# A change to a kernel

A Trainium2 kernel in raw Bass. Each change is traced through the code before it is run; then its result is given, and at the end why.

## The inputs

From the reference program:

~~~python
D_MODEL = 1024
BATCH = 1
SEQ = 256
DEPTH = 2
GRID_W = 64
MEM_LEN = 256
HEAD_DIM = 64
Q_BLOCK = 128
ROPE_THETA = 10000.0
LN_EPS = 1e-5
RMS_EPS = 1e-6
NA_HEADS = 4
NA_ROWS = 8
NA_COLS = 16
GQA_HEADS = 8
GQA_KV_HEADS = 2
GQA_GROUP = GQA_HEADS // GQA_KV_HEADS
MLA_HEADS = 4
MLA_Q_RANK = 256
MLA_KV_RANK = 128
MLA_NOPE = 64
MLA_ROPE = 32
MLA_V = 64
N_BRANCH = 3
A_WIDTH = NA_HEADS * HEAD_DIM
B_WIDTH = GQA_HEADS * HEAD_DIM
C_WIDTH = MLA_HEADS * MLA_V
IN_SPLITS = (A_WIDTH, A_WIDTH, A_WIDTH,
             B_WIDTH, GQA_KV_HEADS * HEAD_DIM, GQA_KV_HEADS * HEAD_DIM,
             MLA_Q_RANK, MLA_KV_RANK, MLA_ROPE,
             N_BRANCH * D_MODEL)
IN_COLS = sum(IN_SPLITS)
MEM_HEADS = 4
MEM_HEAD_DIM = D_MODEL // MEM_HEADS
D_FF = ((8 * D_MODEL // 3 + 127) // 128) * 128
N_EXPERTS = 8
TOP_K = 2
N_DENSE = (DEPTH + 1) // 2
N_MOE = DEPTH // 2
ALPHA = (2 * DEPTH) ** 0.25
BETA = (8 * DEPTH) ** -0.25
ATT_HEADS = D_MODEL // HEAD_DIM
MAX_REACH = 2048
def setup_inputs(seed=0):
    out = dict(first_inputs(seed))
    for name, value in second_inputs(seed + 1).items():
        if name != "x":
            out[name + "_2"] = value
    return out
def setup_inputs(seed=0):
    import zlib
    import numpy as np
    out = dict(_drawn_inputs(seed))
    spreads = {}
    factors = {'na_rpb': 2.83,
     'gqa_q_norm': 8.0,
     'gqa_k_norm': 8.0,
     'mla_q_norm': 4.377,
     'mla_kv_norm': 3.814,
     'ssm_a_re_2': 200.0,
     'ssm_glu_b_2': 8.0,
     'ssm_a_im_2': 30.76,
     'ssm_log_dt_2': 34.648,
     'ssm_b_re_2': 42.792,
     'ssm_b_im_2': 42.856,
     'ssm_c_re_2': 43.44,
     'ssm_c_im_2': 42.568}
    for name, (base, spread) in spreads.items():
        noise = np.random.default_rng([zlib.crc32(name.encode()), seed]).standard_normal(out[name].shape)
        drawn = base * np.exp(spread * noise) if base else spread * noise
        out[name] = jnp.asarray(drawn.astype(out[name].dtype))
    for name, factor in factors.items():
        out[name] = (out[name] * factor).astype(out[name].dtype)
    return out
~~~

## The kernel

This version passes the check below. Parts that the changes do not touch are left out, as marked.

~~~python
import itertools
from contextlib import ExitStack, contextmanager
import numpy as np
import concourse.bass as bass
from concourse import mybir
ALU = mybir.AluOpType
ACT = mybir.ActivationFunctionType
F32 = mybir.dt.float32
U32 = mybir.dt.uint32
AX = mybir.AxisListType
P = 128
T = 256
NT = T // P
D = 1024
KD = D // P
DEPTH = 2
GRID_W = 64
# ... lines 18 to 26 left out
D_FF = ((8 * D // 3 + 127) // 128) * 128
KF = D_FF // P
N_EXPERTS = 8
ALPHA = (2 * DEPTH) ** 0.25
Z_ORDER = (("b_q", 768, 512), ("b_k", 1280, 128), ("b_v", 1408, 128), ("c_dq", 1536, 256), ("c_dkv", 1792, 128),
           ("c_kr", 1920, 32), ("a_v", 512, 256), ("a_q", 0, 256), ("a_k", 256, 256), ("gates", 1952, 3 * D))
B_Q, B_K, B_V, C_DQ, C_DKV, C_KR, A_V, ZN = 0, 512, 640, 768, 1024, 1152, 1184, 1440
Z_WIDTHS = [512, 512, 416, 512] + [512] * 6
PAIRS_A, PAIRS_B, PAIRS_C = NA_HEADS // 2, GQA_HEADS // 2, MLA_HEADS // 2
PAIRS = PAIRS_A + PAIRS_B + PAIRS_C
# ... lines 37 to 52 left out
SLOT = 4096
NSLOT = 5
HID_CHUNKS = D_FF // 256
# ... lines 56 to 61 left out
FEW_DOWN = [4, 4, 4, 4, 4, 2]
# ... lines 63 to 83 left out
        self.eng, self.sems = eng, sems
# ... lines 85 to 89 left out
    def at(self, name, count):
        return self.sems(name), self.value(name, count)
    def next(self, name, k=1):
        self.seen[name] = self.seen.get(name, 0) + k
        return self.at(name, self.seen[name])
    def passed(self, name, k=1):
        self.seen[name] = self.seen.get(name, 0) + k
    @contextmanager
    def loop(self, n, per):
        before = dict(self.seen)
# ... lines 100 to 110 left out
    def __init__(self, name, n, views, filled="banks_filled", uses=0):
        self.name, self.n, self.views, self.filled = name, n, views, filled
        self.next, self.uses = 0, [uses] * n
        self.order = list(range(n))
    def emptied(self, b):
        return f"{self.name}{b}_emptied"
def program(nc, d, out, stop=None):
    ctx = ExitStack()
    with ctx:
        def sb(name, shape, dt=F32):
            return ctx.enter_context(nc.sbuf_tensor(name, shape, dt))
        sem_table = {}
        def sems(name):
            if name not in sem_table:
                sem_table[name] = ctx.enter_context(nc.semaphore(name))
            return sem_table[name]
        weights = sb("weights", [P, NSLOT, SLOT])
        h = sb("h", [P, NT, D])
        hT = sb("hT", [P, KD, T])
        big_flat = sb("big", [P, NT * EVEN_IN])
        att = sb("att", [P, 6144])
# ... lines 132 to 138 left out
        stats = sb("stats", [P, NT, 2, 6])
# ... lines 140 to 198 left out
        d_kept = [prob[:, i, :, :].rearrange("p t n -> p (t n)") for i in range(2)]
# ... lines 200 to 236 left out
        e_yT = att[:, 4096:5120].rearrange("p (k t) -> p k t", t=T)
        e_sig = att[:, 5120:6144].rearrange("p (k t) -> p k t", t=T)
        window = att[:, 4096:6144].rearrange("p (g s t) -> p g s t", g=4, s=NT)
# ... lines 240 to 242 left out
        mem_tile_sums = [[big_flat[:, 4096 + 3072 * b + 1024 * i:5120 + 3072 * b + 1024 * i].rearrange("p (k n) -> p k n", n=256)
                          for i in range(3)] for b in range(2)]
# ... lines 245 to 250 stand in the diff
            (big_flat[:, 9216:10240], prob[:, :, :, :].rearrange("p b t n -> p (b t n)"),
             probT[:, :, :, :].rearrange("p b t n -> p (b t n)")))]
        do_tile_sums = [[v.rearrange("p (k n) -> p k n", n=256) for v in
                         (att[:, 4096:5120], att[:, 5120:6144], big_flat[:, 8192:9216])], odd_tile_sums[1]]
# ... lines 255 to 262 left out
        pair_mem = [ctx.enter_context(nc.psum_tensor(f"pair{i}", [P, NT, 512], F32)) for i in range(2)]
        bank_mem = [ctx.enter_context(nc.psum_tensor(f"bank{i}", [P, 512], F32)) for i in range(4)]
        pairs = Banks("pair", 2, pair_mem)
# ... lines 266 to 268 left out
        jobs, tiles_used = {}, [0]
        ended_in = {}
        block = ctx.enter_context(nc.Block())
        first_mem_tile = len(Z_WIDTHS) + 2 + 3 + 2
        first_ffn_tile = first_mem_tile + 4 + 4
# ... lines 274 to 290 left out
        def _(pe):
# ... lines 292 to 295 left out
            slot_owed = [None]
            filling = [None]
            def mm(o, lhsT, rhs, **flags):
                ins = pe.matmul(o, lhsT, rhs, **flags)
                if slot_owed[0] is not None:
                    ins.then_inc(sems(slot_owed[0]), 1)
                    slot_owed[0] = None
                return ins
            def mm_t(o, src, identity):
                return mm(o, src, identity, is_transpose=True, start=True, stop=True)
            def begin(ring, name, late=False, b=None):
                if b is None:
                    b = ring.order[ring.next % len(ring.order)]
                    ring.next += 1
                if ring.uses[b]:
                    pe.wait_ge(*L.at(ring.emptied(b), ring.uses[b]))
                ring.uses[b] += 1
                if not late:
                    filled[ring.filled] += 1
                jobs[name] = (ring, b, filled[ring.filled], ring.uses[b])
                return ring.views[b]
            def end_late(ins, name):
                ring, b, _, use = jobs[name]
                filled["banks_filled"] += 1
                jobs[name] = (ring, b, filled["banks_filled"], use)
                end(ins)
            def end(ins, ring=banks):
                ins.then_inc(sems(ring.filled), 1)
            def emptied(name):
                ring, b, _, use = jobs[name]
                return L.at(ring.emptied(b), use)
# ... lines 327 to 342 left out
            def next_tile():
                n = tiles_used[0]
                tiles_used[0] += 1
                s = n % NSLOT
                pe.wait_ge(*L.at(f"slot{s}_landed", 16 * (n // NSLOT + 1 + after_few[s])))
                return s
            def all_tile():
# ... lines 350 to 352 left out
                pe.wait_ge(*L.at(f"all{s}_landed", 16 * (n // NSLOT + 1)))
                return s
            def product(name, lhsT, k_tiles, widths, group):
                tiles = weight_tiles(k_tiles, widths, group)
                outs = []
                for c, k0, nk, w, _ in tiles:
                    s = next_tile()
                    n_out = -(-w // 512)
                    if k0 == 0:
                        outs = [begin(pairs, (name, c * n_out + i)) for i in range(n_out)]
# ... lines 363 to 373 left out
                    else:
                        ins.then_inc(sems(f"slot{s}_used"), 1)
            def entry(name, tname, src, widths, ready, in_halves=False):
                ahead, tiles, rows = {}, {}, set()
                for t, c in ((0, 0), (1, 0), (0, 1), (1, 1)) if in_halves else ((0, 0), (0, 1), (1, 0), (1, 1)):
                    if t not in rows:
                        rows.add(t)
                        pe.wait_ge(*L.next(ready))
# ... lines 382 to 396 left out
                    if t == 1:
                        end_late(ins, (name, c))
                        slot_owed[0] = f"slot{s}_used"
                for c in range(2, len(widths)):
                    s, w = next_tile(), widths[c]
                    o = begin(pairs, (name, c))
                    for t in range(NT):
                        for k in range(KD):
                            ins = mm(o[:, t, 0:w], hT_at(k, t), weights[:, s, k * w:(k + 1) * w],
# ... lines 406 to 428 stand in the diff
                    s = next_tile()
                    o = begin(pairs, (name, c), late=True)
                    for t in range(NT):
                        for k in range(nk):
                            ins = mm(o[:, t, 0:w], lhsT(k, t), weights[:, s, k * w:k * w + w],
# ... lines 434 to 452 left out
            def partial_product(outs, lhsT, nk, start, name=None):
                s = next_tile()
                for t in range(NT):
                    for k in range(nk):
                        ins = mm(outs[t], lhsT(k, t), weights[:, s, 512 * k:512 * k + 512],
                                 start=(start and k == 0), stop=(name is not None and k == nk - 1),
                                 skip_group_check=True)
                        if name is None and (t, k) == (NT - 1, nk - 1):
                            ins.then_inc(sems(f"slot{s}_used"), 1)
# ... lines 462 to 466 left out
            def hT_at(k, t):
                return hT[:, k, t * P:(t + 1) * P]
# ... lines 469 to 575 left out
            def mixer(l):
# ... lines 577 to 688 left out
                filling[0] = (name, PAIRS + 2)
                for _ in filler:
                    pass
# ... lines 692 to 700 stand in the diff
                pe.wait_ge(*L.next("mem_landed", 16))
                transpose_rows(("memT", l), lambda t, kk: memory[:, t, kk * P:(kk + 1) * P], KD)
# ... lines 703 to 711 left out
                pe.wait_ge(*emptied((("hT", "mem", l), 2)))
                seven_products(("qT", l, 0), hT_half, mem_sums, mem_tile_sums[1], first=True,
                               second=lambda: pe.wait_ge(*emptied((("hT", "mem", l), KD - 2))))
# ... lines 715 to 729 left out
            def dense_ffn(name, tname):
                assert tiles_used[0] == first_ffn_tile
                outs, tiles = [], []
# ... lines 733 to 754 left out
            def seven_products(name, half, sums, bufs, by_token=False, first=False, second=lambda: None):
# ... lines 756 to 760 left out
                t1, t2, t4 = bufs
# ... lines 762 to 796 left out
            def rows_accumulators(name):
                first, second = begin(pairs, (name, "A"), late=True), begin(pairs, (name, "B"), late=True)
                outs = {1: first[:, 0, :], 2: first[:, 1, :], 5: second[:, 0, :], 3: second[:, 1, :]}
                for i in (1, 2):
                    jobs[name, i] = jobs[name, "A"]
                for i in (5, 3):
                    jobs[name, i] = jobs[name, "B"]
# ... lines 804 to 827 stand in the diff
                slots = []
                def one(i, j, r):
                    v = weights[:, slots[j], 0:1024 * FEW_DOWN[j]].rearrange("p (r k n) -> p r k n", k=2, n=1024)
                    k = 2 * (sum(FEW_DOWN[:j]) // 2 + r)
                    a11, a12, a21, a22 = [hidT[:, k + x, t * P:(t + 1) * P] for t in range(NT) for x in range(2)]
                    s1, s2, s3, s4 = [d_tokens[j][:, x, r, :] for x in range(4)]
                    t1, t2, t4 = [t[:, r, :] for t in d_sums[j]]
                    tokens, block = {1: (a11, v[:, r, 0, 0:512]), 2: (a12, v[:, r, 1, 0:512]), 3: (s4, v[:, r, 1, 512:1024]),
# ... lines 836 to 848 left out
                for i in (1, 2, 6, 5, 3, 7, 4):
                    for j, r in rest:
                        if i == 1 and r == 0:
                            slots.append(next_tile())
                        if i == 6 and r == 0:
                            pe.wait_ge(*L.next("down_sums_ready"))
                        ins = one(i, j, r)
                        if i == 4 and r == FEW_DOWN[j] // 2 - 1 and j < len(FEW_DOWN) - 1:
# ... lines 857 to 862 stand in the diff
                        s = all_tile()
                        o = begin(all_pairs, (name, "up", c))
                        for t in range(NT):
                            for k in range(KD):
                                ins = mm(o[:, t, :], hT_at(k, t), weights[:, s, k * 512:(k + 1) * 512],
# ... lines 868 to 878 left out
                pe.wait_ge(*emptied((name, "hidT", HID_CHUNKS - 1)))
                pe.wait_ge(*emptied((name, "hidT", HID_CHUNKS - 2)))
                outs = [begin(all_pairs, (name, "down", i)) for i in range(2)]
                k0 = 0
                for g, nk in enumerate(DOWN_GROUPS):
# ... lines 884 to 892 left out
                    ins.then_inc(sems(f"all{s}_used"), 1)
                    k0 += nk
                pe.wait_ge(*L.at(f"all{s}_used", (all_tiles[0] - 1) // NSLOT + 2))
# ... lines 896 to 939 left out
            def few_tile(row, s):
                pe.wait_ge(*L.at(f"slot{s}_landed", 16 * (rounds[s] + few_count(row, s))))
            rounds = {}
            def few_group(g):
# ... lines 944 to 951 left out
                for c in range(HID_CHUNKS):
                    shared, owns = few_slots(first_row + c)
                    few_tile(first_row + c, shared)
                    for q, own in enumerate(owns):
# ... lines 956 to 958 left out
                        for k, j, ins in quads(o, lambda k: few_T[:, k, q * P:(q + 1) * P], KD, shared, own, 0, 512,
                                               first=SHARED if final else 0):
                            if final and (k, j) == (KD - 1, SHARED):
                                ins.then_inc(sems(f"slot{shared}_used"), 1)
                            if not final and (k, j) == (KD - 1, SHARED - 1):
                                ins.then_inc(sems(f"slot{own}_used"), 1)
# ... lines 965 to 971 left out
                outs = [[whole[q][:, i, :] for i in range(2)] for q in range(2)]
# ... lines 973 to 1259 left out
            def odd():
# ... lines 1261 to 1281 left out
                for c in range(2):
# ... lines 1283 to 1318 left out
                    else:
                        for i in (1, 2, 6, 5, 3, 7, 4):
                            for half in range(2):
# ... lines 1322 to 1326 left out
                                if i == 4 and half == 0:
                                    ins.then_inc(sems(f"slot{slots[half]}_used"), 1)
# ... lines 1329 to 1341 left out
            def filled(name):
                return L.at(jobs[name][0].filled, jobs[name][2])
            def bank(name):
                ring, b, _, _ = jobs[name]
                return ring.views[b], sems(ring.emptied(b))
            def emptied(name):
                ring, b, _, use = jobs[name]
                return L.at(ring.emptied(b), use)
# ... lines 1350 to 1353 left out
        def _(ve):
# ... lines 1355 to 1357 left out
            def link(ins):
                ins.then_inc(sems("vector_step"), 1)
                ve.wait_ge(*L.next("vector_step"))
# ... lines 1361 to 1382 left out
            def norm_slot():
                s = norms[0] % 2
                norms[0] += 1
                ve.wait_ge(*L.next(f"norm_par{s}_landed", 16))
                return norm_par[:, s, 0, :], norm_par[:, s, 1, :]
# ... lines 1388 to 1400 left out
            def row_norm(t, g, b):
                link(ve.bn_aggr(mv[:, t, :], stats[:, t, :, :]))
                begin_root(rstd[:, t, 0:1], LN_EPS, src=mv[:, t, 1:2])
                link(ve.scalar_tensor_tensor(h[:, t, :], h[:, t, :], mv[:, t, 0:1], g, ALU.subtract, ALU.mult))
                finish_root(rstd[:, t, 0:1])
                ve.scalar_tensor_tensor(h[:, t, :], h[:, t, :], rstd[:, t, 0:1], b, ALU.mult, ALU.add)\
                  .then_inc(sems("normed"), 1)
                L.passed("normed")
            def rows_normed():
                ve.wait_ge(*L.at("normed", L.seen["normed"]))
            def layer_norm():
                for t in range(NT):
                    ve.wait_ge(*L.next(f"x{t}_landed", 16))
# ... lines 1414 to 1422 left out
                ve.wait_ge(*filled((("hT", "mix", 0), 1, 1)))
# ... lines 1424 to 1430 left out
            def pre_row(t, g):
                rows_normed()
                row_stats(h, t)
                row_root(t)
# ... lines 1435 to 1457 stand in the diff
                ve.tensor_tensor(d1, x2, sin, ALU.mult)
                link(ve.tensor_tensor(d2, x2, cos, ALU.mult))
                ve.tensor_tensor(d1, t1, d1, ALU.subtract)
                return ve.tensor_tensor(d2, d2, t2, ALU.add).then_inc(sems(done), 1)
            def heads_max(name, i, scale):
# ... lines 1463 to 1468 left out
            def heads_scaled(name, m):
# ... lines 1470 to 1472 left out
                                 bc(rsum[:, m % 2, :], 2, [P, NT, T]), ALU.mult)\
                  .then_inc(sems("prob_ready"), 1)
# ... lines 1475 to 1480 stand in the diff
                sq = att[:, 2560:2560 + NT * 640].rearrange("p (t n w) -> p t n w", t=NT, w=HD)
                zb = zn[:, :, B_Q:B_Q + 640].rearrange("p t (n w) -> p t n w", w=HD)
# ... lines 1483 to 1547 left out
                def merge(branch, half):
# ... lines 1549 to 1557 left out
                    else:
# ... lines 1559 to 1561 left out
                        if branch == 2:
                            ins.then_inc(sems("merged"), 1)
                        else:
                            link(ins)
                for i in range(PAIRS + 2):
                    if i < PAIRS:
# ... lines 1568 to 1570 left out
                        if i < PAIRS_A:
                            for hh in range(2):
                                ve.wait_ge(*L.next(f"bias{hh}_landed", 16))
# ... lines 1574 to 1581 left out
                    if 1 <= i <= PAIRS:
# ... lines 1583 to 1588 left out
                        for hh in range(2):
                            for t in range(NT):
                                p = m_prob[m % 2][:, hh, t, :]
# ... lines 1592 to 1602 stand in the diff
                def tile(i):
                    return (base + i) % NSLOT, (base + i) // NSLOT + 1
                def summed(src):
                    sums_of_tokens(src, mem_sums).then_inc(sems("token_sums_ready"), 1)
                    L.passed("token_sums_ready")
# ... lines 1608 to 1614 left out
                crossed_tile(("kT", l, 1), mem_kept, lambda t, i: hv[:, 12 + 2 * i:14 + 2 * i, t * P:(t + 1) * P], ahead(2))
                crossed_tile(("v0", l), mem_kept, lambda t, i: memory[:, t, 256 * i:256 * i + 256], ahead(3))
                ve.wait_ge(*emptied((("hT", "mem", l), KD - 2)))
# ... lines 1618 to 1635 stand in the diff
                    link(ve.tensor_tensor(s1, a21, a22, ALU.add))
                    link(ve.tensor_tensor(s2, s1, a11, ALU.subtract))
                    ve.tensor_tensor(s3, a11, a21, ALU.subtract)
                    return ve.tensor_tensor(s4, a12, s2, ALU.subtract)
                def store(name, m):
# ... lines 1641 to 1643 left out
                    if m == MEM_HEADS - 1:
                        ins.then_inc(sems("xo_sums_ready"), 1)
# ... lines 1646 to 1666 stand in the diff
                ve.tensor_copy(logit[:, :, :], o[:, 0, 0:NT * 8].rearrange("p (t n) -> p t n", t=NT)).then_inc(free, 1)
                ve.wait_ge(*emptied(("router", 1)))
# ... lines 1669 to 1762 left out
            def few_sum(g, row=None):
                for t in range(NT):
                    for i in range(2):
                        ve.wait_ge(*filled(("few_sum", g, i, t)))
                        o, free = bank(("few_sum", g, i, t))
                        hc = h[:, t, 512 * i:512 * i + 512]
                        ve.tensor_tensor(hc, hc, o[:, :], ALU.add).then_inc(free, 1)
# ... lines 1770 to 1814 left out
            def ffn_body(name, col):
# ... lines 1816 to 1825 left out
                for i in range(2):
                    ve.wait_ge(*filled((name, "down", i)))
                    o, free = bank((name, "down", i))
                    for t in range(NT):
                        hc = h[:, t, 512 * i:512 * i + 512]
                        ins = ve.scalar_tensor_tensor(hc, o[:, t, :], gate[:, t, col], hc, ALU.mult, ALU.add)
                    ins.then_inc(free, 1)
            def sums_of_tokens(src, dst):
                a11, a12, a21, a22 = [src[:, 4 * j:4 * j + 4, t * P:(t + 1) * P] for t in range(NT) for j in range(2)]
                s1, s2, s3, s4 = dst
# ... lines 1836 to 1839 left out
            def sums_of_tile(at, bufs, done="sums_ready"):
                s, landed = at
                ve.wait_ge(*L.at(f"slot{s}_landed", 16 * landed))
                tile = weights[:, s, :].rearrange("p (k n) -> p k n", n=512)
                b11, b12 = tile[:, 0:4, 0:256], tile[:, 0:4, 256:512]
                b21, b22 = tile[:, 4:8, 0:256], tile[:, 4:8, 256:512]
                t1, t2, t4 = bufs
# ... lines 1847 to 1849 left out
                ve.tensor_tensor(t4, b21, t2, ALU.subtract).then_inc(sems(done), 1)
# ... lines 1851 to 1856 left out
                def add(t, c, a, b):
                    d = dest(t, c)
                    if len(d.shape) == 3:
                        a, b = [v.rearrange("p (i n) -> p i n", n=P) for v in (a, b)]
                    return ve.tensor_tensor(d, a, b, ALU.add)
# ... lines 1862 to 1902 left out
            def sums_of_down(j):
                s, landed = ffn_tile(HID_CHUNKS + j)
                ve.wait_ge(*L.at(f"slot{s}_landed", 16 * landed))
                half, k = FEW_DOWN[j] // 2, sum(FEW_DOWN[:j])
                tile = weights[:, s, 0:1024 * FEW_DOWN[j]].rearrange("p (r k n) -> p r k n", k=2, n=1024)
                b11, b12 = tile[:, :, 0, 0:512], tile[:, :, 0, 512:1024]
                b21, b22 = tile[:, :, 1, 0:512], tile[:, :, 1, 512:1024]
                t1, t2, t4 = d_sums[j]
                a = hidT[:, k:k + 2 * half, :].rearrange("p (r x) t -> p r x t", x=2)
                a11, a12, a21, a22 = [a[:, :, x, t * P:(t + 1) * P] for t in range(NT) for x in range(2)]
                s1, s2, s3, s4 = [d_tokens[j][:, i, :, :] for i in range(4)]
# ... lines 1914 to 1920 left out
                ve.tensor_tensor(t4, b21, t2, ALU.subtract).then_inc(sems("down_sums_ready"), 1)
                L.passed("down_sums_ready")
            def dense_ffn(name):
                ve.wait_ge(*emptied((("hT", "ffn", 0), 1, 1)))
                sums_of_tile(ffn_tile(2), tile_sums[0])
                sums_of_tokens(hT, token_sums).then_inc(sems("token_sums_ready"), 1)
# ... lines 1927 to 1938 left out
                    ve.wait_ge(*L.next("down_tiles_done"))
                    sums_of_down(j)
# ... lines 1941 to 1946 stand in the diff
                def add(t, c, src, done=link, scale=1.0):
                    done(ve.scalar_tensor_tensor(part(t, c), part(t, c), scale, src, ALU.mult, ALU.add))
                def freeing(i):
                    def done(ins):
                        ins.then_inc(bank((name, i))[1], 1)
                        ve.wait_ge(*emptied((name, i)))
                    return done
                first, second = bank((name, "A"))[0], bank((name, "B"))[0]
                p6, p7, p4 = [bank((name, i))[0][:, :] for i in (6, 7, 4)]
                x, k1 = d_kept
                ve.wait_ge(*L.next("rows_kept"))
                add(0, 0, k1, scale=alpha)
                ve.wait_ge(*filled((name, 2)))
                add(0, 0, first[:, 1, :], freeing("A"))
                ve.bn_stats(stats[:, 0, 0, :], part(0, 0))
                ve.wait_ge(*filled((name, 6)))
                freeing(6)(ve.tensor_tensor(x, k1, p6, ALU.add))
                add(0, 1, x, scale=alpha)
                ve.wait_ge(*filled((name, 5)))
                add(0, 1, second[:, 0, :])
                ve.wait_ge(*filled((name, 3)))
                add(0, 1, second[:, 1, :])
                link(ve.bn_stats(stats[:, 0, 1, :], part(0, 1)))
                row_norm(0, *par)
                add(1, 1, second[:, 0, :], freeing("B"), scale=alpha)
                ve.wait_ge(*filled((name, 7)))
                freeing(7)(ve.tensor_tensor(x, x, p7, ALU.add))
                add(1, 1, x)
                ve.bn_stats(stats[:, 1, 1, :], part(1, 1))
                add(1, 0, x, scale=alpha)
                ve.wait_ge(*filled((name, 4)))
                add(1, 0, p4, freeing(4))
                link(ve.bn_stats(stats[:, 1, 0, :], part(1, 0)))
                row_norm(1, *par)
                rows_normed()
            def ffn(l):
                if l == 0:
                    ve.wait_ge(*filled((("hT", "ffn", l), 1, 1)))
# ... lines 1985 to 2223 left out
                def measured(t, c, i):
                    link(ve.bn_stats(last_stats[:, t, 2 * c + i, :], y_part(t, c, i)))
# ... lines 2226 to 2291 left out
        def _(act):
# ... lines 2293 to 2301 left out
            def streamed(where):
                for product in ended_in.get(where, ()):
                    act.wait_ge(*filled(product))
                    o, free = bank(product)
                    act.activation(beside(product), o[:, :, :], ACT.Copy).then_inc(free, 1)
            def exps(name, n, scale, masked):
                for i in range(n + 1):
# ... lines 2309 to 2313 left out
                    for t in range(NT):
                        p = prob[:, i % 2, t, :]
                        src = p if masked else ring.views[b][:, t * T:(t + 1) * T]
                        ins = act.activation(p, src, ACT.Exp, bias=smax[:, i % 2, t:t + 1],
                                             scale=1.0 if masked else scale, accum_out=ssum[:, i % 2, t:t + 1])
# ... lines 2319 to 2335 left out
            def row_copies(name, t):
                for j in range(2):
                    act.wait_ge(*filled((name, t, j)))
                    o, free = bank((name, t, j))
                    act.activation(hT[:, 4 * j:4 * j + 4, t * P:(t + 1) * P],
                                   o[:, :].rearrange("p (k t) -> p k t", t=P), ACT.Copy).then_inc(free, 1)
            def rows(name, roots=1):
# ... lines 2343 to 2351 left out
            def crossed_chunk(name, c):
                o, _ = bank((name, "up", c))
                def keep(i, label, region, done):
                    act.wait_ge(*filled((name, "up", c, label)))
                    act.activation(kept[:, i, :], region, ACT.Copy).then_inc(sems(done), 1)
                def gate(t, ready):
                    act.wait_ge(*ready)
# ... lines 2359 to 2366 left out
                act.activation(kept[:, 2, :], v[:, 0:256], ACT.Copy).then_inc(v_free, 1)
                keep(3, 6, o[:, 0, 0:256], "sixth_kept")
                gate(1, L.next("gate_summed"))
            def rows_kept(name):
# ... lines 2371 to 2376 stand in the diff
                    act.wait_ge(*filled(name + (label,)))
                    act.activation(kept[:, i, :], region, ACT.Copy).then_inc(sems(done), 1)
# ... lines 2379 to 2382 left out
                act.activation(kept[:, 2, :], v[:, 0:256], ACT.Copy).then_inc(v_free, 1)
# ... lines 2384 to 2391 left out
            def mixer(l):
# ... lines 2393 to 2418 left out
                for i in range(PAIRS + 1):
                    if i < PAIRS:
# ... lines 2421 to 2425 left out
                        for hh in range(2):
                            for t in range(NT):
# ... lines 2428 to 2431 left out
                                else:
                                    ins = act.activation(p, ring.views[b][:, hh, t * T:(t + 1) * T], ACT.Exp, bias=low,
                                                         scale=scales[i], accum_out=total)
                        ins.then_inc(sems("exp_done") if i < PAIRS_A else sems(ring.emptied(b)), 1)
                    gates_out((name, i))
                    if i:
# ... lines 2438 to 2441 left out
                        act.activation(m_probT, o.rearrange("p h (j n) -> p h j n", j=NT), ACT.Copy).then_inc(free, 1)
                    if i == 3:
                        evac(("qpeT", l), hv[:, H_QPE, :], view=lambda o: o[:, 0:T])
            def ssm_params():
# ... lines 2446 to 2453 left out
                act.activation(cs, x, ACT.Sin, scale=TURN).then_inc(sems("ssm_lam"), 1)
            act.wait_ge(*L.next("columns_landed", 16))
            for t in range(NT):
                row_root(t)
                for j in range(2):
                    act.wait_ge(*filled((("hT", "mix", 0), t, j)))
                    o, free = bank((("hT", "mix", 0), t, j))
                    for i in range(4):
                        k = 4 * j + i
                        ins = act.activation(hT[:, k, t * P:(t + 1) * P], o[:, i * P:(i + 1) * P], ACT.Identity,
                                             scale=first_columns[:, 0, k:k + 1], bias=first_columns[:, 1, k:k + 1])
                    ins.then_inc(free, 1)
# ... lines 2466 to 2471 stand in the diff
                    row_root(1)
                if on(f"mem{l}"):
# ... lines 2474 to 2476 left out
                    copies(("hT", "mem", l), hT, range(0, KD, 2))
                    act.wait_ge(*emptied(("v0", l)))
                    kept_parts(("qT", l, 0), mem_kept)
# ... lines 2480 to 2486 stand in the diff
                        dense_ffn(("ffn", l))
                        rows_kept((("ffn", l), "down"))
                        ssm_params()
                        rows(("hT", "mix", 1))
# ... lines 2491 to 2506 left out
            if on("even"):
# ... lines 2508 to 2567 left out
                for i in range(n + 1):
# ... lines 2569 to 2577 left out
                    if i:
                        act.wait_ge(*filled(("et", i - 1)))
                        o, free = bank(("et", i - 1))
                        act.activation(e_probT[(i - 1) % 2], o[:, :, 0:3 * P], ACT.Copy).then_inc(free, 1)
# ... lines 2582 to 2588 left out
            if on("odd"):
# ... lines 2590 to 2592 left out
                tiles = [("dz", 2), ("dz", 3)] + [("dgT", c) for c in range(4)]
# ... lines 2594 to 2817 left out
    out, at = np.empty((P, k // P * n), w.dtype), 0
# ... lines 2819 to 2828 left out
    rows = T // GRID_W
# ... lines 2830 to 2847 left out
    for at, rot in ((C_COSB, HD), (C_COSC, ROPE_C)):
# ... lines 2849 to 2923 left out
    par = [a["ssm_a_re_2"][0], a["ssm_a_im_2"][0], np.repeat(a["ssm_log_dt_2"][0][:, None], 64, axis=1)]
# ... lines 2925 to 2948 left out
~~~

## The check

Each version is built for the chip and then run in the instruction-level simulator with its race detector on. The run must end, and the outputs must be finite and agree with the reference within bounds. A version can fail by a data race, a semaphore race, a deadlock, NaN or inf, wrong values, a read of memory that it has not written, or a refusal by the build. The simulator fills memory that was never written with NaN and refuses most reads of bytes that still belong to an earlier tile.

## Change 1, to the kernel above

~~~diff
--- before.py
+++ after.py
@@ -245,6 +245,9 @@
         mem_kept = att[:, 4096:5120].rearrange("p (i n) -> p i n", n=256)
         xo_sums = [big_flat[:, 4096 + 2048 * i:6144 + 2048 * i].rearrange("p (r n) -> p r n", n=512) for i in range(3)]
         xo_tokens = hT_flat.rearrange("p (i r t) -> p i r t", i=4, t=P)
+        wo_sums = [v.rearrange("p (r n) -> p r n", n=512) for v in
+                   (big_flat[:, NT * ZN:NT * ZN + 2048], att[:, 0:2048], big_flat[:, NT * ZN + 2048:NT * ZN + 4096])]
+        wo_tokens = att[:, 2048:4096].rearrange("p (i r t) -> p i r t", i=4, t=P)
         odd_sums = quarters(att[:, 0:2048])
         odd_tile_sums = [[v.rearrange("p (k n) -> p k n", n=256) for v in vs] for vs in (
             (att[:, 2048:3072], att[:, 3072:4096], big_flat[:, 8192:9216]),
@@ -406,23 +409,6 @@
                                      start=(k == 0), stop=(k == KD - 1))
                     end(ins)
                     slot_owed[0] = f"slot{s}_used"
-            def product_rows(name, lhsT, ready=None):
-                tiles = []
-                for t in range(NT):
-                    o = begin(pairs, (name, t), late=True)
-                    for c in range(2):
-                        jobs[name, t, c] = jobs[name, t]
-                        if t == 0:
-                            tiles.append(next_tile())
-                        s = tiles[c]
-                        for k in range(KD):
-                            if ready and (t, c) == (0, 0) and k % 2 == 0:
-                                pe.wait_ge(*L.next(ready))
-                            ins = mm(o[:, c, :], lhsT(k, t), weights[:, s, k * 512:(k + 1) * 512],
-                                     start=(k == 0), stop=(k == KD - 1))
-                        end_late(ins, (name, t, c))
-                        if t == 1:
-                            slot_owed[0] = f"slot{s}_used"
             def product_in_steps(name, lhsT, k_tiles, widths, per_step, copied=True):
                 n = 0
                 for c, k0, nk, w, _ in weight_tiles(k_tiles, widths, k_tiles):
@@ -692,9 +678,8 @@
                 for _ in projected(l, 2, 6, 2, PAIRS - 1):
                     pass
                 banks.order, banks.next = [0, 1, 2, 3], 0
-                def merged_at(k, t):
-                    return hT_at(k, t)
-                product_rows(("o", l), merged_at, ready="merged")
+                seven_rows(("o", l), lambda k, t: hT_at(k, t), wo_sums, wo_tokens, "wo_sums_ready", "merged",
+                           "wo_last_sum")
             def cross(l):
                 memory = big_flat[:, 0:2048].rearrange("p (t n) -> p t n", t=NT)
                 memT = big_flat[:, 2048:4096].rearrange("p (k t) -> p k t", t=T)
@@ -804,24 +789,38 @@
                 for i in (6, 7, 4):
                     outs[i] = begin(banks, (name, i), late=True)[:, :]
                 return outs
-            def seven_rows(name, rows, sums, tokens_of, ready):
-                outs = rows_accumulators(name)
+            def seven_rows(name, rows, sums, tokens_of, ready, each_row=None, last_sum=None):
+                early, later = begin(pairs, (name, "A"), late=True), begin(pairs, (name, "B"), late=True)
+                outs = {2: early[:, 0, :], 5: early[:, 1, :], 3: early[:, 1, :],
+                        1: later[:, 0, :], 6: later[:, 0, :], 7: later[:, 0, :], 4: later[:, 1, :]}
+                for i in outs:
+                    jobs[name, i] = jobs[name, "A" if i in (2, 5, 3) else "B"]
                 left, right = next_tile(), next_tile()
                 lt, rt = [weights[:, s, :].rearrange("p (r k n) -> p r k n", k=2, n=512) for s in (left, right)]
-                for i in (1, 2, 6, 5, 3, 7, 4):
-                    if i == 6:
+                for i in (1, 2, 5, 6, 3, 7, 4):
+                    if i == 5:
                         pe.wait_ge(*L.next(ready))
+                    elif i in (6, 3):
+                        pe.wait_ge(*L.next("rows_kept"))
+                    elif i == 7:
+                        pe.wait_ge(*L.next("sixth_row_added"))
+                    elif i == 4 and last_sum:
+                        pe.wait_ge(*L.next(last_sum))
                     for r in range(4):
+                        if i == 1 and each_row:
+                            pe.wait_ge(*L.next(each_row))
                         a11, a12, a21, a22 = [rows(2 * r + x, t) for t in range(NT) for x in range(2)]
                         s1, s2, s3, s4 = [tokens_of[:, x, r, :] for x in range(4)]
                         t1, t2, t4 = [t[:, r, :] for t in sums]
                         tokens, block = {1: (a11, lt[:, r, 0, :]), 2: (a12, lt[:, r, 1, :]), 3: (s4, rt[:, r, 1, :]),
                                          4: (a22, t4), 5: (s1, t1), 6: (s2, t2), 7: (s3, rt[:, r, 0, :])}[i]
-                        ins = mm(outs[i], tokens, block, start=(r == 0), stop=(r == 3))
+                        ins = mm(outs[i], tokens, block, start=(i in (1, 2, 5, 4) and r == 0), stop=(r == 3),
+                                 skip_group_check=True)
                     end_late(ins, (name, i))
                     if i == 2:
                         slot_owed[0] = f"slot{left}_used"
-                slot_owed[0] = f"slot{right}_used"
+                    elif i == 7:
+                        slot_owed[0] = f"slot{right}_used"
             def dense_down(name):
                 pe.wait_ge(*emptied((name, "up", HID_CHUNKS - 2)))
                 outs = rows_accumulators((name, "down"))
@@ -857,6 +856,7 @@
                             ins.then_inc(sems(f"slot{slots[j]}_used"), 1)
                     end_late(ins, ((name, "down"), i))
                 slot_owed[0] = f"slot{slots[-1]}_used"
+                L.passed("rows_kept")
             def ffn_body(name):
                 for c in range(HID_CHUNKS + 1):
                     if c < HID_CHUNKS:
@@ -1435,23 +1435,6 @@
                 ve.scalar_tensor_tensor(mergedA[:, t, :], h[:, t, :], rstd[:, t, 0:1], g, ALU.mult, ALU.mult)\
                   .then_inc(sems("normed"), 1)
                 L.passed("normed")
-            def residual_norm(name):
-                g, b = norm_slot()
-                for t in range(NT):
-                    o, free = bank((name, t))
-                    for c in range(2):
-                        ve.wait_ge(*filled((name, t, c)))
-                        hc = h[:, t, 512 * c:512 * c + 512]
-                        ins = ve.scalar_tensor_tensor(hc, hc, ALPHA, o[:, c, :], ALU.mult, ALU.add)
-                        if c == 0:
-                            link(ins)
-                        else:
-                            ins.then_inc(free, 1)
-                            ve.wait_ge(*emptied((name, t)))
-                        ins = ve.bn_stats(stats[:, t, c, :], hc)
-                    link(ins)
-                    row_norm(t, g, b)
-                rows_normed()
             def rope(x1, x2, d1, d2, cos, sin, t1, t2, done):
                 ve.tensor_tensor(t1, x1, cos, ALU.mult)
                 link(ve.tensor_tensor(t2, x1, sin, ALU.mult))
@@ -1475,6 +1458,7 @@
                 L.passed("prob_ready")
             def mixer(l):
                 name = ("m", l)
+                wo_tile = (first_ffn_tile + HID_CHUNKS + len(FEW_DOWN) if l else 0) + first_mem_tile - 2
                 for c in range(2):
                     ve.wait_ge(*emptied((("z", l), c)))
                 ve.wait_ge(*L.next("head_gain_landed", 16))
@@ -1592,11 +1576,42 @@
                                 ins = ve.tensor_scalar(p, p, e_rec[:, m % 2, hh, t:t + 1], None, ALU.mult)
                         ins.then_inc(sems("prob_ready"), 1)
                         L.passed("prob_ready")
+                    if i == PAIRS:
+                        weight_sums(wo_tile, wo_sums, 0)
                     merges((name, i))
+                    if i == PAIRS:
+                        weight_sums(wo_tile, wo_sums, 1)
                     if i >= 2:
                         copy((name, "value", i - 2), yT[:, i - 2, :], lambda o: o[:, 0:T])
+                weight_sums(wo_tile, wo_sums, 2)
                 merges((name, PAIRS + 2))
-                residual_norm(("o", l))
+                ve.wait_ge(*L.next("merged", 4))
+                rows = hT[:, :, :].rearrange("p (r x) t -> p r x t", x=2)
+                a11, a12, a21, a22 = [rows[:, :, x, t * P:(t + 1) * P] for t in range(NT) for x in range(2)]
+                s1, s2, s3, s4 = [wo_tokens[:, i, :, :] for i in range(4)]
+                link(ve.tensor_tensor(s1, a21, a22, ALU.add))
+                link(ve.tensor_tensor(s2, s1, a11, ALU.subtract))
+                ve.tensor_tensor(s3, a11, a21, ALU.subtract)
+                ve.tensor_tensor(s4, a12, s2, ALU.subtract).then_inc(sems("wo_sums_ready"), 1)
+                L.passed("wo_sums_ready")
+                weight_sums(wo_tile, wo_sums, 3).then_inc(sems("wo_last_sum"), 1)
+                L.passed("wo_last_sum")
+                rows_added_in_turn(("o", l), norm_slot(), ALPHA)
+            def weight_sums(n, sums, i):
+                (ls, ln), (rs, rn) = [(j % NSLOT, j // NSLOT + 1) for j in (n, n + 1)]
+                lt, rt = [weights[:, s, :].rearrange("p (r k n) -> p r k n", k=2, n=512) for s in (ls, rs)]
+                t1, t2, t4 = sums
+                if i == 0:
+                    ve.wait_ge(*L.at(f"slot{ls}_landed", 16 * ln))
+                    ve.wait_ge(*L.at(f"slot{rs}_landed", 16 * rn))
+                for r in (slice(0, 2), slice(2, 4)):
+                    b11, b12, b21, b22 = lt[:, r, 0, :], rt[:, r, 0, :], lt[:, r, 1, :], rt[:, r, 1, :]
+                    o, a, b = ((t1[:, r, :], b12, b11), (b12, b22, b12), (t2[:, r, :], b22, t1[:, r, :]),
+                               (t4[:, r, :], b21, t2[:, r, :]))[i]
+                    ins = ve.tensor_tensor(o, a, b, ALU.subtract)
+                    if i < 3 or r.start == 0:
+                        link(ins)
+                return ins
             def cross(l):
                 memory = big_flat[:, 0:2048].rearrange("p (t n) -> p t n", t=NT)
                 base = (first_ffn_tile + HID_CHUNKS + len(FEW_DOWN) if l else 0) + first_mem_tile
@@ -1618,18 +1633,6 @@
                 summed(hT)
                 crossed_tile(("qT", l, 0), mem_kept, lambda t, i: hv[:, 2 * i:2 * i + 2, t * P:(t + 1) * P], ahead(4))
                 crossed_tile(("qT", l, 1), mem_kept, lambda t, i: hv[:, 4 + 2 * i:6 + 2 * i, t * P:(t + 1) * P])
-                (ls, ln), (rs, rn) = tile(6), tile(7)
-                lt, rt = [weights[:, s, :].rearrange("p (r k n) -> p r k n", k=2, n=512) for s in (ls, rs)]
-                t1, t2, t4 = xo_sums
-                def weight_sums(i):
-                    if i == 0:
-                        ve.wait_ge(*L.at(f"slot{ls}_landed", 16 * ln))
-                        ve.wait_ge(*L.at(f"slot{rs}_landed", 16 * rn))
-                    for r in (slice(0, 2), slice(2, 4)):
-                        b11, b12, b21, b22 = lt[:, r, 0, :], rt[:, r, 0, :], lt[:, r, 1, :], rt[:, r, 1, :]
-                        o, a, b = ((t1[:, r, :], b12, b11), (b12, b22, b12), (t2[:, r, :], b22, t1[:, r, :]),
-                                   (t4[:, r, :], b21, t2[:, r, :]))[i]
-                        link(ve.tensor_tensor(o, a, b, ALU.subtract))
                 def token_sums_of(m):
                     a11, a12, a21, a22 = [yT[:, 2 * m + x, t * P:(t + 1) * P] for t in range(NT) for x in range(2)]
                     s1, s2, s3, s4 = [xo_tokens[:, i, m, :] for i in range(4)]
@@ -1646,21 +1649,21 @@
                         L.passed("xo_sums_ready")
                 name = ("x", l)
                 heads_max(name, 0, MEM_HD ** -0.5)
-                weight_sums(0)
+                weight_sums(base + 6, xo_sums, 0)
                 heads_max(name, 1, MEM_HD ** -0.5)
                 heads_scaled(name, 0)
-                weight_sums(1)
+                weight_sums(base + 6, xo_sums, 1)
                 heads_max(name, 2, MEM_HD ** -0.5)
                 heads_scaled(name, 1)
-                weight_sums(2)
+                weight_sums(base + 6, xo_sums, 2)
                 heads_scaled(name, 2)
                 store((name, "value", 0), 0)
                 heads_max(name, 3, MEM_HD ** -0.5)
                 heads_scaled(name, 3)
-                weight_sums(3)
+                weight_sums(base + 6, xo_sums, 3)
                 for m in range(1, MEM_HEADS):
                     store((name, "value", m), m)
-                rows_added(("xo", l), norm_slot(), ALPHA)
+                rows_added_in_turn(("xo", l), norm_slot(), ALPHA)
             def route():
                 ve.wait_ge(*filled(("router", 1)))
                 o, free = bank(("router", 1))
@@ -1941,6 +1944,40 @@
                 sums_of_down(5)
                 ssm_params()
                 rows_added((name, "down"), norm_slot())
+            def rows_added_in_turn(name, par, alpha):
+                k5, k1 = d_kept
+                early, early_free = bank((name, "A"))
+                later, later_free = bank((name, "B"))
+                def add(t, c, src, scale=1.0):
+                    part = h[:, t, 512 * c:512 * c + 512]
+                    return ve.scalar_tensor_tensor(part, part, scale, src, ALU.mult, ALU.add)
+                def measured(t, c):
+                    return ve.bn_stats(stats[:, t, c, :], h[:, t, 512 * c:512 * c + 512])
+                ve.wait_ge(*L.next("rows_kept"))
+                link(add(0, 0, k1, alpha))
+                ve.wait_ge(*filled((name, 2)))
+                link(add(0, 0, early[:, 0, :]))
+                measured(0, 0)
+                ve.wait_ge(*L.next("rows_kept"))
+                link(add(1, 1, k5, alpha))
+                ve.wait_ge(*filled((name, 6)))
+                add(0, 1, later[:, 0, :], alpha).then_inc(sems("sixth_row_added"), 1)
+                ve.wait_ge(*L.next("sixth_row_added"))
+                ve.wait_ge(*filled((name, 3)))
+                add(0, 1, early[:, 1, :]).then_inc(early_free, 1)
+                ve.wait_ge(*emptied((name, "A")))
+                link(measured(0, 1))
+                row_norm(0, *par)
+                ve.wait_ge(*filled((name, 7)))
+                link(add(1, 0, later[:, 0, :], alpha))
+                link(add(1, 1, later[:, 0, :]))
+                measured(1, 1)
+                ve.wait_ge(*filled((name, 4)))
+                add(1, 0, later[:, 1, :]).then_inc(later_free, 1)
+                ve.wait_ge(*emptied((name, "B")))
+                link(measured(1, 0))
+                row_norm(1, *par)
+                rows_normed()
             def rows_added(name, par, alpha=1.0):
                 def part(t, c):
                     return h[:, t, 512 * c:512 * c + 512]
@@ -2371,6 +2408,11 @@
                 act.wait_ge(*filled((name, 1)))
                 o, _ = bank((name, "A"))
                 act.activation(d_kept[1], o[:, 0, :], ACT.Copy).then_inc(sems("rows_kept"), 1)
+            def rows_kept_in_turn(name):
+                for label, dest, o in ((1, d_kept[1], bank((name, "B"))[0][:, 0, :]),
+                                       (5, d_kept[0], bank((name, "A"))[0][:, 1, :])):
+                    act.wait_ge(*filled((name, label)))
+                    act.activation(dest, o, ACT.Copy).then_inc(sems("rows_kept"), 1)
             def kept_parts(name, kept):
                 o, _ = bank(name)
                 def keep(i, label, region, done):
@@ -2466,6 +2508,7 @@
             for l in range(DEPTH):
                 if on(f"mix{l}"):
                     mixer(l)
+                    rows_kept_in_turn(("o", l))
                     row_root(0)
                     if on(f"mem{l}"):
                         copies(("memT", l), big_flat[:, 2048:4096].rearrange("p (k t) -> p k t", t=T), range(0, KD, 2))
@@ -2480,7 +2523,7 @@
                     act.wait_ge(*emptied(("qT", l, 0)))
                     kept_parts(("qT", l, 1), mem_kept)
                     exps(("x", l), MEM_HEADS, MEM_HD ** -0.5, False)
-                    rows_kept(("xo", l))
+                    rows_kept_in_turn(("xo", l))
                     rows(("hT", "ffn", l))
                 if on(f"ffn{l}"):
                     if l == 0:
~~~

### Trace

1. Hunks in order.
- Views: `wo_sums` on `big_flat[NT*ZN ...]` (2880:4928 and 4928:6976) and `att[:, 0:2048]`; `wo_tokens` on `att[:, 2048:4096]`.
- PE: `product_rows` is removed; the mixer calls `seven_rows(("o", l), ...)` with "merged" and "wo_last_sum".
- PE `seven_rows`: two pairs instead of six accumulators, order 1,2,5,6,3,7,4, new waits on `rows_kept`, `sixth_row_added` and `last_sum`, and a new point for releasing the right slot.
- PE `dense_down`: `L.passed("rows_kept")`.
- DVE: `residual_norm` is removed; the mixer gets `weight_sums`, token sums, `wo_sums_ready` and `wo_last_sum`. `weight_sums` becomes shared, with arguments.
- DVE cross: calls with `base + 6, xo_sums`; `rows_added_in_turn` replaces `rows_added`.
- ACT: `rows_kept_in_turn` for "o" and "xo".

2. Does the new product algebra hold? With `lt[:, r, 0]`=b11, `lt[:, r, 1]`=b21, `rt[:, r, 0]`=b12 and `rt[:, r, 1]`=b22: t1=b12-b11, b12 is overwritten by b22-b12, t2=b22-t1, t4=b21-t2. The accumulators end as early0=P2, early1=P5 then P5+P3, later0=P1, P1+P6, P1+P6+P7, and later1=P4. The adds are (0,0)=k1+P2, (0,1)=(P1+P6)+(P5+P3), (1,1)=k5+(P1+P6+P7), (1,0)=(P1+P6+P7)+P4. Each is the Winograd form, and each `h` part is scaled by alpha exactly once. The values agree.

3. Do the start flags suit the bits? `start=(i in (1, 2, 5, 4) and r == 0)`: 1 opens later0, 2 early0, 5 early1, 4 later1. These are four separate banks, since a pair is `[P, NT, 512]` in F32 and each half fills 2 KiB. 6 and 7 add onto later0, 3 onto early1. The Trainium skill's PSUM page says that the first flag clears a whole bank's bits; no open group shares its bank with another opening group. Closed.

4. Can PE write a bank that ACT or DVE is reading? ACT reads later0 (P1) and raises `rows_kept`; 6 waits for it. ACT reads early1 (P5) and raises it again; 3 waits for that. DVE reads later0 after `filled 6` and raises `sixth_row_added`; 7 waits. 4 writes later1, which nobody reads before `filled 4`. DVE reads early0 after `filled 2`, and nothing later writes it. ACT and DVE do not meet either: DVE's later0 read follows its second `rows_kept` wait, and its early1 read comes after that. `early_free` and `later_free` are raised by the last reads of their pairs, behind those same waits. No bank conflict.

5. Are the counters level? ACT raises `rows_kept` 2 for "o" and 2 for "xo" per layer, plus 1 in the dense `rows_kept`. PE takes 2 and 2 by `L.next` and passes the one in `dense_down`. DVE takes 2 and 2, and 1 in `rows_added`. `sixth_row_added` has one increment per call and one `L.next` on each engine. "merged" is taken four times by PE, one per r, and as 4 by DVE. Level, with a single incrementing engine for each.

6. Can the waits close a cycle? PE at 6 waits for ACT, which needs only product 1. PE at 3 needs ACT's copy of 5. PE at 7 needs DVE past `norm_slot`, and past `filled 2`, two `rows_kept` (raised by ACT) and `filled 6`, whose products 1, 2, 5 and 6 are all issued earlier on PE. PE at 4 needs `wo_last_sum`, which DVE raises before entering `rows_added_in_turn`. No cycle among the printed lines. `weight_sums` at `i == PAIRS` needs tiles 15 and 16 (layer 0: `first_mem_tile - 2` = 17-2) in slots 0 and 1; these wait only for tiles 10 and 11 to be used, two tiles before the last five of the mixer.

7. Do the lives of the weight slots fit the sums that read them? For layer 0, left is tile 15 (slot 0) and right is tile 16 (slot 1). PE releases the left slot thus:
   `if i == 2: slot_owed[0] = f"slot{left}_used"`
and `mm` attaches that increment to the next matmul, which is i=5, r=0. In front of it stands only `pe.wait_ge(*L.next(ready))`, with ready = "wo_sums_ready". So slot0_used rises when the first matmul of 5 completes.

8. What does DVE still read in slot 0 then? In the mixer:
   `ve.tensor_tensor(s4, a12, s2, ALU.subtract).then_inc(sems("wo_sums_ready"), 1)`
   `weight_sums(wo_tile, wo_sums, 3).then_inc(sems("wo_last_sum"), 1)`
For i=3 the entry is `(t4[:, r, :], b21, t2[:, r, :])`, with `b21 = lt[:, r, 1, :]`, and lt is the left slot. Both trips, r=0:2 and r=2:4, are issued after the increment of `wo_sums_ready`. Each covers 1024 fp32 elements per partition, while the releasing matmul needs only 512 columns. DVE can still be reading slot 0 when slot0_used has risen.

9. Does anything else hold back the refill? `wo_last_sum` is awaited only at `elif i == 4 and last_sum`, after products 5, 6, 3 and 7, and so long after the release. The next tile for slot 0 is tile 20 = base+3, a cross tile that PE, through `next_tile`, and DVE, through `ahead(3)`, expect there. The DMA issuing lines are left out. The printed protocol gives `slot{s}_used` as the sign that a slot is free, and `wo_last_sum` is a new name in the diff that no loader hunk waits on. The DMA write of slot 0 and the DVE read of b21 are therefore unordered.

10. Is this the same for "xo"? There `weight_sums(base + 6, xo_sums, 3)` precedes `store` for m=1 to 3, and `xo_sums_ready` comes from m = MEM_HEADS-1. The left slot's release is behind every read of b21. Only the "o" call, whose last sum was moved past the ready signal, is exposed. The right slot is also safe: sum 3 reads no b12 or b22, and its release after 7 follows PE's own reads.

11. Remaining places. t4 goes to big_flat 4928:6976 after all merges, and 4 waits `wo_last_sum` before it reads t4. `wo_tokens` is written after `L.next("merged", 4)`, and 5 waits for it. Whether t1 at 2880:4928 (written at `i == PAIRS`) and t2 in att 0:2048 fall on live gates or merge buffers rests on lines left out. `d_kept` lies on prob; ACT writes it only after product 1, which for "o" follows the merged rows, hence after the heads' work.

12. Forecast: the arithmetic, banks and counters close. The fault is the left slot freed at product 5 while `weight_sums(..., 3)` still reads `lt[:, r, 1, :]`. It is present on every schedule as an unordered pair of a DMA write and a DVE read, so the race detector should report it in layer 0's mixer before any wrong value is compared. The remaining doubt is an unseen wait in the loader.

Verdict before the run: it fails with a data race (chance of passing: 9 in 100).

### Result

The version failed with a data race.

~~~text
RaceCondition: Single-core race (core 0)
WRITE(weights) without proper synchronization with prior op READ(weights) which is DVE instruction #180, but this WRITE is only synchronized with DVE instructions through #179. The current op is SDMA packets on HWDGE queue of SP (qSPDynamicHW) engines 0,1,2,3,4,5,6,7,8,9,10,11,12,13,14,15 (#26 on engine 0).
Prior Instruction I-8948 : DVE TensorTensor out=[dt.float32@big_set+4928:[[10240, 128], [1, 1024]]] in=[dt.float32@weights_set+512:[[20480, 128], [1024, 2], [1, 512]], dt.float32@att_set:[[6144, 128], [1, 1024]]] op=AluOpType.subtract  update:S[vector_step]++1
Current Instruction I-12888 :  SP DMACopy wait:S[slot0_used]>=4 out=[dt.float32@weights_set:[[20480, 128], [1, 4096]]] in=[dt.float32@in_mem_wq_set:[[8192, 128], [1, 4096]]] queue=qSPDynamicHW mode=Copy oob_is_err=True cce_op=AluOpType.bypass single_packet=False ant_dge_precooked=True  update:S[slot0_landed]+=16
~~~

## Trying a fix

Steps 7 to 9 found this. I-8948, DVE #180, is a `t4` half of `weight_sums(..., 3)`, reading `b21` at `weights_set+512`; I-12888 refills slot 0 on `slot0_used>=4`, synchronized only through #179. The release must follow `wo_last_sum`; product 3 can carry both without needing `norm_slot`.

~~~diff
--- before.py
+++ after.py
@@ -803,8 +803,8 @@
                     elif i in (6, 3):
                         pe.wait_ge(*L.next("rows_kept"))
+                        if i == 3 and last_sum:
+                            pe.wait_ge(*L.next(last_sum))
                     elif i == 7:
                         pe.wait_ge(*L.next("sixth_row_added"))
-                    elif i == 4 and last_sum:
-                        pe.wait_ge(*L.next(last_sum))
                     for r in range(4):
                         if i == 1 and each_row:
@@ -818,5 +818,5 @@
                                  skip_group_check=True)
                     end_late(ins, (name, i))
-                    if i == 2:
+                    if i == 6:
                         slot_owed[0] = f"slot{left}_used"
                     elif i == 7:
~~~

The left release now rides on the first matmul of product 3, behind `wo_last_sum`, so both `b21` reads precede the refill. Product 4 still follows that wait in PE order. Each slot keeps one increment per use, and DVE raises `wo_last_sum` before it needs any row product or `norm_slot`, so no printed cycle forms. What remains is a fault hidden behind this one, such as a live buffer under `wo_sums` in left-out lines. Chance of passing: 80 in 100.

The patched version passed the check.

The run confirms that the patch cures the race in the simulator; the patched version was not run on a chip. It gives up the overlap of the last "o" weight sum with product 3, while that with 5 and 6 stays possible. Product 7 could not overlap it before either, since it waits for `sixth_row_added`, which DVE raises after `wo_last_sum`. "The left release now rides on the first matmul of product 3, behind `wo_last_sum`" is true only for "o": "xo" passes no `last_sum`, and its later release is more order than needed.

## Why change 1 failed

The rule is the code's own protocol: `slot0_used` must follow every reader of the slot, on DVE as well as on PE. Before the change, "o" used `product_rows`, where PE was the only printed reader of these tiles, so PE's own release was enough. A chip is exposed too: the Trainium skill's architecture page calls unsynchronised access to the same memory a real hazard. Actual corruption was not run.

The trace in hindsight. The forecast was right. Steps 7 and 8 decided it. Recounted, tiles 0, 5, 10 and 15 use slot 0, so tile 20 as the refill needs four releases.

A detail of step 1 is false: it says six accumulators, but the old `rows_accumulators` gave the seven products seven, in two pairs and three banks. Nothing in the forecast rests on it.

Step 9 rested on the loader, which is left out; the message confirms that the reload waits on `slot0_used`. Its mention of `ahead(3)` also leans on lines left out. Step 11 left open whether t1 and t2 overwrite live gate or merge buffers; the patched version leaves those writes alone and passes, which settles it for the simulator only. Step 10's finding that "xo" is safe stands: the later release there in the patched version was not needed for this fault.

To carry over. When a weight sum is moved past the signal that lets the matmuls start, check that the increment freeing the slot it reads also follows that sum, not only the matmuls' own reads, or that the refill waits for the sum in some other way.
